# A change to a kernel

A Trainium2 kernel in raw Bass. Each change is traced through the code before it is run; then its result is given, and at the end why.

## The inputs

From the reference program:

~~~python
D_MODEL = 1024
BATCH = 1
SEQ = 512
DEPTH = 2
N_EVEN = (DEPTH + 1) // 2
N_ODD = DEPTH // 2
HG_HEADS = 4
HG_DK = 128
HG_DV = 128
HG_WIDTH = HG_HEADS * HG_DK
HG_CHUNK = 32
CV_CH = D_MODEL - HG_HEADS * HG_DV
CV_K = 31
IN_COLS = 4 * HG_WIDTH + 2 * CV_CH
POOL_WINDOWS = (2, 4, 8, 16)
POOL_GROUPS = len(POOL_WINDOWS)
POOL_CH = D_MODEL // POOL_GROUPS
MEM_LEN = 256
XA_HEADS = 4
XA_DH = D_MODEL // XA_HEADS
D_FF = -(-(8 * D_MODEL) // (3 * 256)) * 256
ALPHA = (2 * DEPTH) ** 0.25
BETA = (8 * DEPTH) ** -0.25
LN_EPS = 1e-5
RMS_EPS = 1e-6
N_A_LAYERS = DEPTH // 2
N_B_LAYERS = DEPTH - N_A_LAYERS
GLA_HEADS = 4
GLA_KEY_DIM = D_MODEL // 2
GLA_VAL_DIM = D_MODEL
GLA_HK = GLA_KEY_DIM // GLA_HEADS
GLA_HV = GLA_VAL_DIM // GLA_HEADS
GLA_GATE_RANK = 16
GLA_GATE_NORM = 16.0
GLA_CHUNK = 64
A_PROJ = 2 * GLA_KEY_DIM + 2 * GLA_VAL_DIM + GLA_GATE_RANK
SWA_HEAD_DIM = 64
SWA_Q_HEADS = D_MODEL // SWA_HEAD_DIM
SWA_GROUP = 8
SWA_KV_HEADS = SWA_Q_HEADS // SWA_GROUP
def setup_inputs(seed=0):
    out = dict(first_inputs(seed))
    for name, value in second_inputs(seed + 1).items():
        if name != "x":
            out[name + "_2"] = value
    return out
def setup_inputs(seed=0):
    import zlib
    import numpy as np
    out = dict(_drawn_inputs(seed))
    spreads = {}
    factors = {'lb_param': 4.502,
     'mem_ln_g': 8.0,
     'mem_ln_b': 3.469,
     'hg_norm_g': 8.0,
     'cv_b': 5.804,
     'cv_ln_g': 8.0,
     'cv_ln_b': 8.0,
     'pool_scale': 6.3,
     'a_onorm_2': 4.872,
     'kv_norm_2': 8.0,
     'b_sinks_2': 35.172,
     'ln_mlp_2': 3.784,
     'ln_final_2': 7.449}
    for name, (base, spread) in spreads.items():
        noise = np.random.default_rng([zlib.crc32(name.encode()), seed]).standard_normal(out[name].shape)
        drawn = base * np.exp(spread * noise) if base else spread * noise
        out[name] = __import__('jax').numpy.asarray(drawn.astype(out[name].dtype))
    for name, factor in factors.items():
        out[name] = (out[name] * factor).astype(out[name].dtype)
    return out
~~~

## The kernel

This version passes the check below. Parts that the changes do not touch are left out, as marked.

~~~python
import math
from contextlib import ExitStack
import numpy as np
import concourse.bass as bass
from concourse import mybir
F32 = mybir.dt.float32
F32R = mybir.dt.float32r
U32 = mybir.dt.uint32
ACT = mybir.ActivationFunctionType
ALU = mybir.AluOpType
AX = mybir.AxisListType
D, T, P = 1024, 512, 128
KT = D // P
TT = T // P
MEM = 256
MT = MEM // P
# ... lines 17 to 20 left out
HEADS = 4
# ... lines 22 to 30 left out
UNITS = {}
N_UNITS = 0
for _name, _n in STAGES:
    UNITS[_name] = N_UNITS
# ... lines 35 to 78 left out
FILL = {}
def plan_banks():
    used, full = [0] * 8, [0] * 8
    def fill(key, bank, unit=None):
        FILL[key] = (bank, used[bank], 0, unit, full[bank] + 1, 0)
        used[bank] += 1
        full[bank] += unit is None
    def loop(trips, units_per_trip, fills):
# ... lines 87 to 89 left out
        for key, b, unit in fills:
            FILL[key] = (b, u[b], per[b], unit, v[b] + 1, per_full[b] if unit is None else units_per_trip)
            u[b] += 1
            v[b] += unit is None
# ... lines 94 to 96 left out
    def pair(stage, j):
        n = UNITS[stage] + j
        fill((stage, j, 0), 2 * (n % 2))
        fill((stage, j, 1), 2 * (n % 2) + 1, n)
    def pairs(stage, n):
        for j in range(n):
            pair(stage, j)
    def norm(name, has_mean=True):
# ... lines 105 to 110 stand in the diff
            fill((name, "kend", h), 5)
# ... lines 112 to 129 stand in the diff
            if h >= 2:
                for d in range(2):
                    fill((name, "o", h - 2, d), 2 * (h % 2) + d)
# ... lines 133 to 138 stand in the diff
            f += [((name, tag, "g", 0), 0, None), ((name, tag, "g", 1), 1, c)]
# ... lines 140 to 144 left out
    def chunks(name, gated):
        c, k = UNITS[name], 2 if gated else 1
        for f in ups(name, "first", c, gated):
            fill(*f)
# ... lines 149 to 157 left out
        for f in downs(name, "last", c):
            fill(*f)
    pairs("ag0", 1), pairs("a0", 1), pairs("ag1", 1), pairs("f", 2)
    norm("memn")
    pairs("g", 2), pairs("a1", 1), pairs("q", 2), pairs("v", 2)
    linear_attention("hg", HG_FILLER)
    norm("cvn")
    for l in range(2):
        if l == 0:
            pairs("mixo", 4)
        else:
            for m in range(KT):
# ... lines 170 to 177 stand in the diff
            pairs(FILLER["xan0"], 2)
        chunks(f"ffn{l}", True)
        norm(f"ffnn{l}")
        if l == 0:
            pairs(FILLER["ffnn0"], 2)
    fill(("glr", 0, 0), 2 * (UNITS["glr"] % 2), UNITS["glr"])
    norm("r0", False)
    fill(("r0", "tok"), 6)
# ... lines 186 to 192 stand in the diff
    chunks("mlp0", False)
    for m in range(2):
        fill(("bias", m), 4 + m % 2)
    norm("r2", False)
    fill(("r2", "tok"), 6)
    pairs("sk", 1)
# ... lines 199 to 214 stand in the diff
    norm("fin", False)
LOOP_TRIPS = {True: (FFN_CHUNKS - 1) // 2, False: (MLP_CHUNKS - 2) // 2}
FILLER = {"mixn0": "mk1a", "xan0": "mk1b", "ffnn0": "mv1a", "mixn1": "mv1b"}
SUMMED = 2
HG_FILLER = [("mk0", j) for j in range(4)] + [("mv0", j) for j in range(4)]
SWA_ITEMS = 16
# ... lines 221 to 223 left out
class Tally:
    def __init__(self, eng, sem):
        self.eng, self.sem, self.n, self.i, self.per = eng, sem, 0, None, 0
    def step(self, ins):
        ins.then_inc(self.sem, 1)
        self.n += 1
        return self.n
    def wait(self, n=None):
# ... lines 232 to 248 left out
    "tile_ready",
# ... lines 250 to 270 left out
def build(nc, x, mem, params, consts, table, w_gk2, sinks, w, out):
    scratch = nc.dram_tensor("rel_scratch", [16, 384], F32, kind="Internal").ap()
    with ExitStack() as ctx:
        def sb(stack, name, shape, dt=F32):
            return stack.enter_context(nc.sbuf_tensor(name, shape, dt))
        def new_sem(name):
            return ctx.enter_context(nc.semaphore(name))
# ... lines 278 to 289 left out
        act_steps, dve_steps, out_stored = new_sem("act_steps"), new_sem("dve_steps"), new_sem("out_stored")
# ... lines 291 to 296 left out
        alias = ExitStack()
# ... lines 298 to 307 left out
        sq = sb(ctx, "sq", [P, 2, T])
# ... lines 309 to 332 left out
        hg = sb(mixer, "hg", [P, HEADS, T])
# ... lines 334 to 344 left out
        qf = sb(cross_mem, "qf", [P, KT, T])
        pr = sb(cross_mem, "pr", [P, 2, TT, MEM])
        pT = sb(cross_mem, "pT", [P, 2, MT, T])
# ... lines 348 to 353 left out
        ffn_mem.close()
# ... lines 355 to 359 left out
        pool_mem.close()
        first.close()
        second = ExitStack()
        mh = sb(second, "mh", [P, 2, 2, T])
# ... lines 364 to 376 stand in the diff
        wgk = sb(gla_mem, "wgk", [P, HEADS * P])
        scan64 = sb(gla_mem, "scan64", [P, T])
        gg = sb(gla_mem, "gg", [P, KT, T])
        gla_mem.close()
# ... lines 381 to 386 left out
        vt = sb(swa_mem, "vt", [P, TT * P])
# ... lines 388 to 399 left out
        def wait_full(eng, key, i=None):
            b, _, _, unit, n, per = FILL[key]
            if unit is None:
                eng.wait_ge(bank_full[b], at(i, per, n))
            else:
                eng.wait_ge(unit_used, at(i, per, unit + 1))
# ... lines 406 to 409 left out
        def wait_drained(eng, key, i=None):
            b, n, per = FILL[key][:3]
            eng.wait_ge(bank_free[b], at(i, per, n + 1))
# ... lines 413 to 418 left out
        def pair_keys(stage, n=4):
# ... lines 420 to 477 left out
        def _(pe):
# ... lines 479 to 485 left out
            def full(ins, key):
                b, _, _, unit, _, _ = FILL[key]
                ins.then_inc(bank_full[b] if unit is None else unit_used, 1)
            def weights(c, lo, n):
                return w_hi[:, c % 2, lo:lo + n], w_lo[:, c % 2, lo:lo + n]
            def tile_ready(k):
                seen.next("tile_ready")
            def xtile(k):
                return xh[:, k, :], xl[:, k, :]
            def feature_unit(stage, j, src=xtile, n=T, ready=None):
                c = UNITS[stage] + j
                pe.wait_ge(w_lo_ready, c + 1)
                for m in range(2):
                    wait_free(pe, (stage, j, m))
                for k in range(KT):
                    if ready:
                        ready(k)
                    for m in range(2):
                        last = mm3(bank((stage, j, m))[:, 0:n], weights(c, k * 256 + m * P, P), src(k), k == 0, k == KT - 1)
                        if k == KT - 1:
                            full(last, (stage, j, m))
# ... lines 507 to 541 left out
            def rms_norm_sums(name, token_major=False):
# ... lines 543 to 550 left out
                if token_major:
                    wait_free(pe, tok)
                    for t in range(TT):
                        a = slice(t * P, (t + 1) * P)
                        mm(bank(tok)[:, t:t + 1], sum_q[:, a], ones[:, 0:1], True, False)
                        for m in range(SUMMED):
                            last = mm(bank(tok)[:, t:t + 1], sq[:, m, a], ones[:, 0:1], False, m == SUMMED - 1)
# ... lines 558 to 560 left out
            def filler(stage):
                for j in range(2):
                    if stage[:2] == "mk":
                        feature_unit(stage, j, mem_src, MEM)
                    else:
                        token_unit(stage, j, mem_src, MT)
# ... lines 567 to 573 stand in the diff
                        stage, jj = filler[j]
                        if stage == "mk0":
                            feature_unit(stage, jj, mem_src, MEM)
                        else:
                            token_unit(stage, jj, mem_src, MT)
                def square_sum(h):
                    key = (name, "ssq", h)
                    seen.next("osq_ready")
                    wait_free(pe, key)
# ... lines 583 to 589 stand in the diff
                        a = slice(t * P, (t + 1) * P)
                        last = mm(bank((name, "scores", h))[:, a], k[:, h, a], q[:, h, a], True, True)
                    full(last, (name, "scores", h))
                    wait_free(pe, (name, "kend", h))
                    for t in range(TT):
# ... lines 595 to 600 stand in the diff
                    wait_drained(pe, (name, "scores", h))
                    wait_drained(pe, (name, "kend", h))
                    for d in range(dv):
                        wait_free(pe, (name, "o", h, d))
                        for t in range(TT):
                            a = slice(t * P, (t + 1) * P)
                            mm(bank((name, "o", h, d))[:, a], v_at(t, h * w_ + d * P, P), sum_x[:, a], t == 0, False)
                    def state_steps(t):
                        key = (name, "ds", h, t)
                        wait_free(pe, key)
                        for c in range(cpt):
                            if t * cpt + c == T // chunk - 1:
                                break
                            last = mm(bank(key)[:, c * w_:(c + 1) * w_], kpad[:, t, c * P:(c + 1) * P],
                                      v_at(t, h * w_, w_), True, True)
                        full(last, key)
                    def across_chunks(t):
                        wait_drained(pe, (name, "ds", h, t))
                        for c in range(t * cpt, (t + 1) * cpt):
                            if c == 0:
                                continue
                            a = slice(c * chunk, (c + 1) * chunk)
                            for d in range(dv):
                                s = (c % slots) * w_ + d * P
                                end = c == T // chunk - 1
# ... lines 626 to 646 stand in the diff
                            key = (name, "s", h, g)
                            wait_free(pe, key)
                            for t in range(2):
                                for d in range(2):
                                    f = 2 * h + d
                                    last = mm(bank(key)[:, t * MEM:(t + 1) * MEM],
                                              qf[:, f, (2 * g + t) * P:(2 * g + t + 1) * P], keys[l][:, f, :], d == 0, d == 1)
# ... lines 654 to 659 stand in the diff
                            key = (name, "o", g, d)
                            wait_free(pe, key)
                            for mt in range(MT):
                                v = mt * D + g * 2 * P + d * P
                                last = mm(bank(key)[:, :], values[l][:, v:v + P], pT[:, g % 2, mt, :], mt == 0, mt == 1)
                            full(last, key)
                    if 1 <= h <= HEADS:
                        g = h - 1
                        seen.next("p_ready")
                        for mt in range(MT):
                            key = (name, "pT", g, mt)
                            wait_free(pe, key)
                            for t in range(TT):
# ... lines 673 to 678 stand in the diff
                k_ = 2 if gate else 1
                def up(tag, c, i=None, ready=None):
                    for which in ("g", "u") if gate else ("u",):
# ... lines 682 to 684 left out
                        for k in range(KT):
                            if ready:
                                ready(k)
# ... lines 688 to 692 left out
                        ready = None
# ... lines 694 to 736 left out
            token_unit("v", 0, xtile, TT)
            token_unit("v", 1, xtile, TT)
# ... lines 739 to 741 left out
            linear_attention("hg", 32, (hq, hk, hs), kend_hg, lambda t, c, n: hv[:, t, c:c + n], henb, 1, HG_FILLER)
            def mixed_ready(k):
                if k == 3:
                    layer_norm_sums("cvn", lambda k: cacc[:, k, :], lambda k: pe.wait_ge(sem["conv_ready"], k + 1), 4)
                tile_ready(k)
            for j in range(4):
                feature_unit("mixo", j, ready=mixed_ready if j == 0 else None)
# ... lines 749 to 758 stand in the diff
                if l == 0:
                    filler(FILLER["xan0"])
                chunks(f"ffn{l}", tile_ready)
                residual_norm(f"ffnn{l}", last_down_keys(f"ffn{l}"))
                if l == 0:
                    filler(FILLER["ffnn0"])
                    c = UNITS["pool"]
                    pe.wait_ge(w_lo_ready, c + 1)
                    for m in range(KT):
                        g = m // 2
                        if m % 2 == 0:
                            seen.next("tile_ready", 2)
# ... lines 771 to 803 left out
            def tile_and_sums(name):
                def ready(k):
# ... lines 806 to 815 left out
            def kv_ready(k):
                tile_ready(k)
# ... lines 818 to 822 left out
            feature_unit("sk", 0, ytile, ready=kv_ready)
# ... lines 824 to 835 stand in the diff
                        wait_drained(pe, ("sq", hp // 2, 1))
                    for j in range(2):
                        key = ("swa", "s", it, j)
# ... lines 839 to 847 left out
                if it >= 2:
# ... lines 849 to 853 left out
                    for j in range(2):
                        wait_drained(pe, ("swa", "pT", g, j))
# ... lines 856 to 866 left out
                if 1 <= it <= SWA_ITEMS:
                    g = it - 1
                    nn = g % 2
                    for j in range(2):
                        key = ("swa", "pT", g, j)
                        seen.next("p_ready")
                        wait_free(pe, key)
                        pv = mh[:, g % 2, j, :]
# ... lines 875 to 880 stand in the diff
            rms_norm_sums("fin")
        @block.scalar
        def _(act):
# ... lines 884 to 887 left out
            def split_hi(c, i=None, per=0):
                if c >= N_UNITS:
                    return
                act.wait_ge(raw_loaded[c % 2], at(i, 8 * per, 16 * (c // 2 + 1)))
                if c >= 2:
                    act.wait_ge(unit_used, at(i, per, c - 1))
                act.activation(w_hi[:, c % 2, :], w_raw[:, c % 2, :], ACT.Copy).then_inc(w_hi_ready, 1)
# ... lines 895 to 897 left out
            def drain_pair(stage, j, dst, n=T, func=ACT.Copy, **kw):
                for m in range(2):
                    drain((stage, j, m), dst(m), bank((stage, j, m))[:, 0:n], func, **kw)
# ... lines 901 to 911 left out
            def mean_stats(name, n, count=T, split=None):
# ... lines 913 to 915 left out
                drain(key, mean[:, 0:count], bank(key)[:, 0:count], scale=1.0 / n)
# ... lines 917 to 920 left out
            def rms_stats(name):
                wait_drained(act, (name, "sq"))
                inverse_root(rstd[:, :], "rstd_ready")
            def apply_norm(param, l, then, n, stage=None):
                def copy_out(j):
                    if stage[:2] == "mk":
                        f = 4 * "ab".index(stage[3]) + 2 * j
                        drain_pair(stage, j, lambda m: mk1[:, f + m, :], MEM)
                    else:
                        f = 512 * "ab".index(stage[3]) + 256 * j
                        drain_pair(stage, j, lambda m: mv1[:, m * D + f:m * D + f + 256], MEM)
# ... lines 932 to 1005 left out
            def linear_attention(name, chunk, b_, eb, kend, kpad, scale, dv, out_tile, filler):
                def prepare(h):
                    if h == 0:
                        seen.next("b_ready", HEADS)
                    if h:
                        seen.next("kq_ready")
                        wait_full(act, (name, "kend", h - 1))
                    give(act.activation(eb[:, :], b_[:, h, :], ACT.Exp, scale=scale), "eb_ready")
                    give(act.activation(kend[:, :], b_[:, h, :], ACT.Exp, scale=-scale), "eb_ready")
                def unit(j):
                    if filler:
                        stage, jj = filler[j]
                        c = UNITS[stage] + jj
                        split_hi(c + 1)
                        if stage == "mk0":
                            drain_pair(stage, jj, lambda m: mk[:, 2 * jj + m, :], MEM)
                        else:
                            drain_pair(stage, jj, lambda m: mv[:, m * D + jj * 256:m * D + (jj + 1) * 256], MEM)
                def finish(h):
                    wait_drained(act, (name, "ssq", h))
# ... lines 1026 to 1031 left out
                for h in range(HEADS):
# ... lines 1033 to 1046 left out
                    unit(2 * h + 1)
                    for d in range(dv):
                        drain((name, "o", h, d), out_tile(h, d), bank((name, "o", h, d))[:, :])
                    for d in range(dv):
                        wait_drained(act, (name, "o", h, d))
                        last = act.activation(sq[:, 1 - d, :], out_tile(h, d), ACT.Square)
# ... lines 1053 to 1061 stand in the diff
                            key = (name, "s", h, t // 2)
                            last = act.activation(pr[:, h % 2, t, :], bank(key)[:, (t % 2) * MEM:(t % 2 + 1) * MEM], ACT.Exp,
                                                  bias=rmax[:, h % 2, t:t + 1], accum_out=rsum[:, h % 2, t:t + 1])
                            if t % 2:
                                free(last, key)
                    if h >= 2:
                        for d in range(2):
                            key = (name, "o", h - 2, d)
                            wait_full(act, key)
                            high(2 * (h - 2) + d, bank(key)[:, :])
# ... lines 1072 to 1077 stand in the diff
            split_hi(0)
            for k in range(2, KT):
# ... lines 1080 to 1086 left out
            split_hi(U + 1)
            drain_pair("ag0", 0, lambda m: sga[:, m, :], func=ACT.Sigmoid)
            split_hi(U + 2)
            split_hi(U + 3)
            drain_pair("ag1", 0, lambda m: cacc[:, 2 + m, :], func=ACT.Sigmoid)
# ... lines 1092 to 1110 left out
            drain_pair("q", 0, lambda m: hq[:, m, :])
# ... lines 1112 to 1118 left out
            drain_pair("q", 1, lambda m: hq[:, 2 + m, :])
# ... lines 1120 to 1132 left out
            for k in range(4):
                if k == 2:
                    split_hi(UNITS["mixo"] + 1)
                seen.next("zn_ready")
                steps.step(act.activation(cacc[:, k, :], cacc[:, k, :], ACT.Silu, scale=col("cv_g", k), bias=col("cv_lb", k)))
# ... lines 1138 to 1140 left out
            for l in range(2):
                act.preload_act_table_set("natural_log_exp_and_others")
# ... lines 1143 to 1153 stand in the diff
                act.preload_act_table_set("silu_and_others")
                chunks(f"ffn{l}")
                act.preload_act_table_set("natural_log_exp_and_others")
                mean_stats(f"ffnn{l}", D, split=behind(f"ffnn{l}"))
# ... lines 1158 to 1204 left out
            for j in range(4):
                split_hi(UNITS["gv"] + j + 1)
                for m in range(2):
                    key = ("gv", j, m)
                    wait_full(act, key)
                    for t in range(2):
                        tt = 2 * m + t
                        last = act.activation(gv[:, tt, j * 256:(j + 1) * 256], bank(key)[:, t * 256:(t + 1) * 256], ACT.Copy,
                                              scale=rtok[:, tt:tt + 1])
# ... lines 1214 to 1232 left out
            split_hi(UNITS["sk"] + 1)
# ... lines 1234 to 1236 left out
            split_hi(UNITS["sv"] + 1)
            seen.next("rtok_ready")
            key = ("sv", 0, 0)
            wait_full(act, key)
# ... lines 1241 to 1249 stand in the diff
                        seen.next("rowmax_ready")
                        for n in range(2):
                            lo = P if 2 * nn + n == 0 else 0
                            s_ = mh[:, it % 2, j, n * 256 + lo:(n + 1) * 256]
                            act.activation(s_, s_, ACT.Exp, bias=rmax[:, it % 2, 2 * j + n:2 * j + n + 1],
                                           accum_out=rsum[:, it % 2, 2 * j + n:2 * j + n + 1])
                        h = 2 * hp + j
                        give(act.activation(rsnk[:, it % 2, 2 * j:2 * j + 2], rmax[:, it % 2, 2 * j:2 * j + 2], ACT.Exp,
                                            bias=skb[:, h:h + 1]), "e_ready")
                if it >= 2 and it % 2:
                    hp = (it - 2) // 2
                    key = ("swa", "o", hp)
                    wait_full(act, key)
                    high(hp, bank(key)[:, :])
                if 1 <= it <= SWA_ITEMS:
                    g = it - 1
                    lo = P if g % 2 == 0 else 0
# ... lines 1267 to 1272 stand in the diff
            chunks("mlp1")
            rms_stats("fin")
        @block.vector
        def _(dve):
# ... lines 1277 to 1284 left out
            def split_lo(c, i=None, per=0):
                if c >= N_UNITS:
                    return
                dve.wait_ge(w_hi_ready, at(i, per, c + 1))
                dve.tensor_tensor(w_lo[:, c % 2, :], w_raw[:, c % 2, :], w_hi[:, c % 2, :].bitcast(F32), ALU.subtract)\
                   .then_inc(w_lo_ready, 1)
# ... lines 1291 to 1373 left out
                give(rest(k, xs[:, k, :]), "tile_ready")
# ... lines 1375 to 1381 left out
                    give(rest(k, xs[:, k, :], col(f"{gain}_g{l}", k)), "tile_ready")
# ... lines 1383 to 1435 left out
            def conv_taps(pair):
                done = [0, 0]
                for j in range(TAPS):
                    for m in range(2):
# ... lines 1440 to 1444 left out
                        else:
                            dve.wait_ge(dve_steps, done[m])
                            ins = dve.scalar_tensor_tensor(a, u, wj, a, ALU.mult, ALU.add)
                        if j < TAPS - 1:
                            done[m] = steps.step(ins)
# ... lines 1450 to 1452 left out
            conv = {"it": iter(())}
            def taps(n):
                for _ in range(n):
                    if next(conv["it"], 0) == 0:
                        return
# ... lines 1458 to 1464 stand in the diff
                    seen.next("eb_ready", 2)
                    dve.tensor_tensor(q[:, h, :], q[:, h, :], eb[:, :], ALU.mult)
                    steps.step(dve.tensor_copy(dec, eb[:, :].rearrange("p (c t) -> p c t", t=chunk)[:, :, chunk - 1]))
                    steps.step(dve.tensor_tensor(k[:, h, :], k[:, h, :], kend[:, :], ALU.mult))
                    steps.wait()
                    give(dve.tensor_tensor(kend[:, :].rearrange("p (c t) -> p c t", t=chunk),
                                           k[:, h, :].rearrange("p (c t) -> p c t", t=chunk),
                                           dec.unsqueeze(2).broadcast_to([P, nch, chunk]), ALU.mult), "kq_ready")
                def unit(j):
                    if filler:
                        stage, jj = filler[j]
                        split_lo(UNITS[stage] + jj + 1)
                def state_steps(h, t):
                    key = (name, "ds", h, t)
                    dec = hdec[:, h % 2, :]
                    wait_full(dve, key)
                    n = min(cpt, nch - 1 - t * cpt)
                    for c in range(n):
# ... lines 1483 to 1489 stand in the diff
                        else:
                            ins = dve.scalar_tensor_tensor(to, states[:, (i % slots) * w_:(i % slots + 1) * w_],
                                                           dec[:, i:i + 1], src, ALU.mult, ALU.add)
                        if c == n - 1:
                            free(ins, key)
                            wait_drained(dve, key)
                        else:
                            steps.step(ins)
                            steps.wait()
# ... lines 1499 to 1505 left out
                def outputs(h):
                    for d in range(dv):
                        give(rest(dv * h + d, out_tile(h, d)), "tile_ready")
# ... lines 1509 to 1511 left out
                for h in range(HEADS):
                    key = (name, "scores", h)
                    wait_full(dve, key)
                    free(dve.copy_predicated(sum_x[:, :].rearrange("p (t s) -> p t s", t=TT),
# ... lines 1516 to 1524 stand in the diff
                    state_steps(h, 1)
# ... lines 1526 to 1529 left out
                    taps(1)
                    state_steps(h, 2)
                    state_steps(h, 3)
                    unit(2 * h + 1)
                    taps(4)
                taps(99)
# ... lines 1536 to 1544 stand in the diff
                            wait_full(dve, key)
                            m = rmax[:, h % 2, 2 * g:2 * g + 2]
                            last = dve.reduce_max(m, bank(key)[:, :].rearrange("p (t n) -> p t n", t=2), AX.X)
                        steps.step(last)
                        steps.wait()
                        m = rmax[:, h % 2, :]
                        give(dve.tensor_scalar(m, m, -1.0, None, ALU.mult), "rowmax_ready")
                    if 1 <= h <= HEADS:
                        g = h - 1
                        wait_drained(dve, (name, "s", g, 1))
                        wait_drained(dve, (name, "s", g, 0))
                        steps.step(dve.reciprocal(rinv[:, g % 2, :], rsum[:, g % 2, :]))
                        steps.wait()
                        for t in range(TT):
                            p_ = pr[:, g % 2, t, :]
                            last = dve.tensor_scalar(p_, p_, rinv[:, g % 2, t:t + 1], None, ALU.mult)
                        give(last, "p_ready")
                    if h >= 2:
                        for d in range(2):
                            key = (name, "o", h - 2, d)
                            wait_full(dve, key)
                            free(rest(2 * (h - 2) + d, bank(key)[:, :]), key)
                    if 1 <= h <= HEADS:
# ... lines 1568 to 1573 stand in the diff
            steps.wait()
            steps.step(dve.tensor_tensor(lbm[:, :], lbm[:, :], lbp[:, 2, :], ALU.max))
            steps.wait()
            give(dve.tensor_tensor(lbs[:, :, :], lbp, lbm[:, :].unsqueeze(1).broadcast_to([P, 3, 4]), ALU.subtract), "lbd_ready")
            for k in range(2):
                give(rest(k, xs[:, k, :]), "tile_ready")
            split_lo(0)
            for k in range(2, KT):
                give(rest(k, xs[:, k, :]), "tile_ready")
            seen.next("lbe_ready")
            steps.step(dve.tensor_tensor(lbm[:, :], lbs[:, 0, :], lbs[:, 1, :], ALU.add))
# ... lines 1585 to 1605 left out
            conv["it"] = conv_taps(0)
# ... lines 1607 to 1629 left out
            conv["it"] = conv_taps(1)
# ... lines 1631 to 1651 left out
            def clear_kpad():
                taps(8)
                wait_full(dve, ("v", 1, 1))
                give(dve.memset(kend_hg, 0.0), "kpad_ready")
            linear_attention("hg", 32, hq, hk, hb, heb, henb, hmask[:, :], hs, 1, lambda h, d: hq[:, h, :],
                             lambda h, d: hg[:, h, :], lambda h, d: col("hg_g", h), HG_FILLER, clear_kpad)
# ... lines 1658 to 1660 left out
            normalise("cvn", 512, lambda k: cacc[:, k, :], 4, lambda k: give(rest(4 + k, cacc[:, k, :]), "tile_ready"), UNITS["mixo"])
            residual(pair_keys("mixo"), UNITS["mixo"], 4, True, ALPHA, first=1)
# ... lines 1663 to 1671 stand in the diff
                chunks(f"ffn{l}", True)
                if l == 0:
                    dve.memset(pa[:, :, 0:PAD], 0.0)
                    steps.step(dve.memset(pb[:, :, 0:PAD], 0.0))
# ... lines 1676 to 1702 left out
                            give(rest(k, pp[:, k, :]), "tile_ready")
# ... lines 1704 to 1767 left out
            for k in range(KT):
                give(rest(k, xs[:, k, :], col("kvn", k), yh, yl), "tile_ready")
            mean_square(("r2", "sq"), D)
            token_rstd("r2")
            for k in range(KT):
                if k == 2:
                    split_lo(UNITS["sk"] + 1)
                give(rest(k, xs[:, k, :], col("mix2_g1", k)), "tile_ready")
            seen.next("rstd_ready")
            for m in range(2):
                key = ("sk", 0, m)
                wait_full(dve, key)
                free(dve.tensor_tensor(kk[:, m, :], bank(key)[:, :], rstd[:, :], ALU.mult), key)
# ... lines 1781 to 1788 stand in the diff
                    free(dve.scalar_tensor_tensor(qv[:, 2 * j + m, :], bank(key)[:, :], 0.125, rstd[:, :], ALU.mult, ALU.mult), key)
# ... lines 1790 to 1796 stand in the diff
                        key, h = ("swa", "s", it, j), 2 * hp + j
                        s_ = mh[:, it % 2, j, :]
                        m_ = rmax[:, it % 2, 2 * j:2 * j + 2]
                        wait_full(dve, key)
                        if nn == 0:
# ... lines 1802 to 1805 left out
                            steps.step(dve.reduce_max(m_[:, 1:2], s_[:, 2 * P:], AX.X))
# ... lines 1807 to 1813 left out
                if 1 <= it <= SWA_ITEMS:
                    g = it - 1
                    for j in range(2):
                        seen.next("e_ready")
                        d_ = rinv[:, g % 2, 2 * j:2 * j + 2]
                        steps.step(dve.tensor_tensor(d_, rsum[:, g % 2, 2 * j:2 * j + 2], rsnk[:, g % 2, 2 * j:2 * j + 2], ALU.add))
                        steps.wait()
                        steps.step(dve.reciprocal(d_, d_))
# ... lines 1822 to 1827 left out
                if it >= 2 and it % 2:
# ... lines 1829 to 1834 stand in the diff
            seen.next("rstd_ready")
            chunks("mlp1", False)
            mean_square(("fin", "sq"), D)
# ... lines 1838 to 1844 left out
def pack_weights(i):
# ... lines 1846 to 1851 left out
    ab, gla, kv = i["ab_w_in"][0], i["a_w_in_2"][0], i["w_kv_2"]
# ... lines 1853 to 1917 left out
~~~

## The check

Each version is built for the chip and then run in the instruction-level simulator with its race detector on. The run must end, and the outputs must be finite and agree with the reference within bounds. A version can fail by a data race, a semaphore race, a deadlock, NaN or inf, wrong values, a read of memory that it has not written, or a refusal by the build. The simulator fills memory that was never written with NaN and refuses most reads of bytes that still belong to an earlier tile.

## Change 1, to the kernel above

~~~diff
--- before.py
+++ after.py
@@ -105,6 +105,22 @@
         if has_mean:
             fill((name, "mean"), 6)
         fill((name, "sq"), 7)
+    def gla():
+        for h in range(HEADS + 1):
+            if h:
+                fill(("gla", "ssq", h - 1), 3)
+            if h == HEADS:
+                break
+            if h == 0:
+                fill(("gla", "scores", 0), 4)
+                fill(("gla", "kend", 0), 5)
+            fill(("gla", "o", h, 0), 6)
+            fill(("gla", "o", h, 1), 7)
+            for t in range(TT):
+                fill(("gla", "ds", h, t), t)
+            if h + 1 < HEADS:
+                fill(("gla", "scores", h + 1), 4)
+                fill(("gla", "kend", h + 1), 5)
     def linear_attention(name, filler):
         for h in range(HEADS):
             fill((name, "scores", h), 4)
@@ -112,18 +128,24 @@
             if filler:
                 pair(*filler[2 * h])
             if h:
-                fill((name, "ssq", h - 1), 6 + h % 2 if name == "hg" else h % 4)
-            for d in range(1 if name == "hg" else 2):
-                fill((name, "o", h, d), 6 + h % 2 if name == "hg" else 6 + d)
+                fill((name, "ssq", h - 1), 6 + h % 2)
+            fill((name, "o", h, 0), 6 + h % 2)
             fill((name, "ds", h, 0), 4)
             fill((name, "ds", h, 1), 5)
             if filler:
                 pair(*filler[2 * h + 1])
             fill((name, "ds", h, 2), 4)
             fill((name, "ds", h, 3), 5)
-        fill((name, "ssq", HEADS - 1), 6 if name == "hg" else 0)
+        fill((name, "ssq", HEADS - 1), 6)
+    def queries_ahead(stage, step, steps):
+        for j in range(4):
+            if j >= 2:
+                step(j - 2)
+            pair(stage, j)
+        for s in range(2, steps):
+            step(s)
     def cross(name):
-        for h in range(HEADS + 2):
+        def step(h):
             if h < HEADS:
                 fill((name, "s", h, 0), 4)
                 fill((name, "s", h, 1), 5)
@@ -133,6 +155,16 @@
             if 1 <= h <= HEADS:
                 fill((name, "pT", h - 1, 0), 6)
                 fill((name, "pT", h - 1, 1), 7)
+        return step
+    def swa(it):
+        if it < SWA_ITEMS:
+            for j in range(2):
+                fill(("swa", "s", it, j), 4 + 2 * (it % 2) + j)
+        if it >= 2 and it % 2 == 0:
+            fill(("swa", "o", (it - 2) // 2), 2 + it // 2 % 2)
+        if 1 <= it <= SWA_ITEMS:
+            for j in range(2):
+                fill(("swa", "pT", it - 1, j), j)
     def ups(name, tag, c, gated):
         f = []
         if gated:
@@ -170,8 +202,7 @@
                 fill(("pool", 0, m), (4 + m) % 8, UNITS["pool"] if m == KT - 1 else None)
         norm(f"mixn{l}")
         pairs(FILLER[f"mixn{l}"], 2)
-        pairs(f"xq{l}", 4)
-        cross(f"xa{l}")
+        queries_ahead(f"xq{l}", cross(f"xa{l}"), HEADS + 2)
         pairs(f"xo{l}", 4)
         norm(f"xan{l}")
         if l == 0:
@@ -186,7 +217,7 @@
     for h in range(HEADS):
         fill(("gkz", h), 4 + h)
     pairs("gq", 2), pairs("gk", 2), pairs("gg", 4), pairs("gv", 4)
-    linear_attention("gla", None)
+    gla()
     pairs("go", 4)
     fill(("vec", 0), 4)
     norm("r1", False)
@@ -199,16 +230,7 @@
     for m in range(2, 8):
         fill(("bias", m), 4 + m % 2)
     fill(("sv", 0, 0), 2 * (UNITS["sv"] % 2), UNITS["sv"])
-    pairs("sq", 4)
-    for it in range(SWA_ITEMS + 2):
-        if it < SWA_ITEMS:
-            for j in range(2):
-                fill(("swa", "s", it, j), 4 + 2 * (it % 2) + j)
-        if it >= 2 and it % 2 == 0:
-            fill(("swa", "o", (it - 2) // 2), 2 + it // 2 % 2)
-        if 1 <= it <= SWA_ITEMS:
-            for j in range(2):
-                fill(("swa", "pT", it - 1, j), j)
+    queries_ahead("sq", swa, SWA_ITEMS + 2)
     pairs("so", 4)
     norm("r3", False)
     chunks("mlp1", False)
@@ -364,13 +386,14 @@
         kend_gla = sb(alias, "kend_gla", [P, TT, 2 * P])[:, :, :]
         alias.close()
         mhh = sb(second, "mhh", [P, 2, 2, T], F32R)
+        gs = sb(alias, "gs", [P, 8 * 2 * P])
+        alias.close()
         mhl = sb(second, "mhl", [P, 2, 2, T], F32R)
         gla_mem = ExitStack()
         gb = sb(gla_mem, "gb", [P, HEADS, T])
         gk = sb(gla_mem, "gk", [P, HEADS, T])
         gq = sb(gla_mem, "gq", [P, HEADS, T])
         gv = sb(gla_mem, "gv", [P, TT, D])
-        gs = sb(gla_mem, "gs", [P, 4 * 2 * P])
         geb = sb(gla_mem, "geb", [P, T])
         genb = sb(gla_mem, "genb", [P, T])
         gmask = sb(gla_mem, "gmask", [P, P])
@@ -567,7 +590,7 @@
             def linear_attention(name, chunk, kq, kpad, v_at, eb_kend, dv, filler):
                 q, k, kend, states = kq[0], kq[1], eb_kend, kq[2]
                 cpt = P // chunk
-                slots = 2 * cpt
+                slots = 8
                 w_ = dv * P
                 def unit(j):
                     if filler:
@@ -583,7 +606,7 @@
                     for d in range(dv):
                         last = mm(bank(key)[:, :], ones[:, :], sq[:, 1 - d, :], d == 0, d == dv - 1)
                     full(last, key)
-                for h in range(HEADS):
+                def open_head(h):
                     seen.next("kq_ready")
                     wait_free(pe, (name, "scores", h))
                     for t in range(TT):
@@ -595,6 +618,11 @@
                         a = slice(t * P, (t + 1) * P)
                         last = pe.transpose(bank((name, "kend", h))[:, a], kend[:, a], ident[:, :])
                     full(last, (name, "kend", h))
+                if not filler:
+                    open_head(0)
+                for h in range(HEADS):
+                    if filler:
+                        open_head(h)
                     unit(2 * h)
                     if h:
                         square_sum(h - 1)
@@ -626,21 +654,36 @@
                                 last = mm(bank((name, "o", h, d))[:, a], states[:, s:s + P], q[:, h, a], False, end)
                                 if end:
                                     full(last, (name, "o", h, d))
-                        if t == 1:
+                        if t == 1 and filler:
                             last.then_inc(sem["inter_done"], 1)
-                    state_steps(0)
-                    state_steps(1)
-                    unit(2 * h + 1)
-                    across_chunks(0)
-                    state_steps(2)
-                    across_chunks(1)
-                    state_steps(3)
+                    if filler:
+                        state_steps(0)
+                        state_steps(1)
+                        unit(2 * h + 1)
+                        across_chunks(0)
+                        state_steps(2)
+                        across_chunks(1)
+                        state_steps(3)
+                    else:
+                        for t in range(TT):
+                            state_steps(t)
+                        across_chunks(0)
+                        across_chunks(1)
+                        if h + 1 < HEADS:
+                            open_head(h + 1)
                     across_chunks(2)
                     across_chunks(3)
                 square_sum(HEADS - 1)
+            def queries_ahead(stage, step, steps, ready):
+                for j in range(4):
+                    if j >= 2:
+                        step(j - 2)
+                    feature_unit(stage, j, ready=ready if j == 0 else None)
+                for s in range(2, steps):
+                    step(s)
             def cross_attention(l):
                 name = f"xa{l}"
-                for h in range(HEADS + 2):
+                def step(h):
                     if h < HEADS:
                         wait_drained(pe, (f"xq{l}", h, 1))
                         for g in range(2):
@@ -654,6 +697,8 @@
                             full(last, key)
                     if h >= 2:
                         g = h - 2
+                        if l == 1 and g == 0:
+                            wait_drained(pe, ("mv1b", 1, 1))
                         for mt in range(MT):
                             wait_drained(pe, (name, "pT", g, mt))
                         for d in range(2):
@@ -673,6 +718,7 @@
                                 last = pe.transpose(bank(key)[:, t * P:(t + 1) * P],
                                                     pr[:, g % 2, t, mt * P:(mt + 1) * P], ident[:, :])
                             full(last, key)
+                return step
             def chunks(name, ready):
                 U, base, gate = UNITS[name], chunk_base[name], gated[name]
                 hh, hl = (fhh, fhl) if gate else (mhh, mhl)
@@ -749,10 +795,8 @@
             residual_norm("mixn0", pair_keys("mixo"))
             for l in range(2):
                 filler(FILLER[f"mixn{l}"])
-                for j in range(4):
-                    feature_unit(f"xq{l}", j, ready=tile_ready if j == 0 else None)
-                wait_drained(pe, ("mv0", 3, 1) if l == 0 else ("mv1b", 1, 1))
-                cross_attention(l)
+                wait_drained(pe, ("mv0", 3, 1) if l == 0 else ("mk1b", 1, 1))
+                queries_ahead(f"xq{l}", cross_attention(l), HEADS + 2, tile_ready)
                 for j in range(4):
                     feature_unit(f"xo{l}", j, ready=(lambda k: wait_drained(pe, (f"xa{l}", "o", k // 2, k % 2))) if j == 0 else None)
                 residual_norm(f"xan{l}", pair_keys(f"xo{l}"))
@@ -824,12 +868,12 @@
             for m in range(2, 8):
                 bias_tile(m)
             token_unit("sv", 0, ytile, TT, P)
-            for j in range(4):
-                feature_unit("sq", j, ready=tile_ready if j == 0 else None)
             qv = sf[:, :].rearrange("p (k t) -> p k t", k=KT)
-            wait_drained(pe, ("sk", 0, 1))
-            wait_drained(pe, ("sv", 0, 0))
-            for it in range(SWA_ITEMS + 2):
+            def swa(it):
+                if it == 0:
+                    wait_drained(pe, ("sk", 0, 1))
+                if it == 2:
+                    wait_drained(pe, ("sv", 0, 0))
                 if it < SWA_ITEMS:
                     hp, nn = it // 2, it % 2
                     if nn == 0:
@@ -875,6 +919,7 @@
                         for s_ in range(1 if nn == 0 else 0, 4):
                             last = pe.transpose(bank(key)[:, s_ * P:(s_ + 1) * P], pv[:, s_ * P:(s_ + 1) * P], ident[:, :])
                         full(last, key)
+            queries_ahead("sq", swa, SWA_ITEMS + 2, tile_ready)
             for j in range(4):
                 feature_unit("so", j, ready=(lambda k: wait_drained(pe, ("swa", "o", k))) if j == 0 else None)
             chunks("mlp1", tile_and_sums("r3"))
@@ -1053,9 +1098,17 @@
                         if d == dv - 1:
                             give(last, "osq_ready")
                 finish(HEADS - 1)
+            def queries_ahead(split, drain_unit, step, steps):
+                for j in range(4):
+                    split(j)
+                    if j >= 2:
+                        step(j - 2)
+                    drain_unit(j)
+                for s in range(2, steps):
+                    step(s)
             def cross_attention(l):
                 name = f"xa{l}"
-                for h in range(HEADS + 2):
+                def step(h):
                     if h < HEADS:
                         seen.next("rowmax_ready")
                         for t in range(TT):
@@ -1072,6 +1125,7 @@
                     if 1 <= h <= HEADS:
                         key = (name, "pT", h - 1, 0)
                         drain(key, pT[:, (h - 1) % 2, 0, :], bank(key)[:, :])
+                return step
             act.wait_ge(x_loaded[0], 16)
             for k in range(2):
                 high(k, xs[:, k, :])
@@ -1143,11 +1197,9 @@
                 mean_stats(f"mixn{l}", D, split=behind(f"mixn{l}"))
                 stage = FILLER[f"mixn{l}"]
                 apply_norm("mix", l, high_of_xs, UNITS[stage], stage)
-                for j in range(4):
-                    if j:
-                        split_hi(UNITS[f"xq{l}"] + j + 1)
-                    drain_pair(f"xq{l}", j, lambda m: qf[:, 2 * j + m, :], scale=0.0625)
-                cross_attention(l)
+                queries_ahead(lambda j: j and split_hi(UNITS[f"xq{l}"] + j + 1),
+                              lambda j: drain_pair(f"xq{l}", j, lambda m: qf[:, 2 * j + m, :], scale=0.0625),
+                              cross_attention(l), HEADS + 2)
                 residual(pair_keys(f"xo{l}"), UNITS[f"xo{l}"], 4, f"xan{l}")
                 stage = FILLER.get(f"xan{l}")
                 apply_norm("xa", l, high_of_xs, UNITS[stage or f"ffn{l}"], stage)
@@ -1241,9 +1293,7 @@
             for t in range(TT):
                 last = act.activation(vt[:, t * P:(t + 1) * P], bank(key)[:, t * P:(t + 1) * P], ACT.Copy, scale=rtok[:, t:t + 1])
             free(last, key)
-            for j in range(4):
-                split_hi(UNITS["sq"] + j + 1)
-            for it in range(SWA_ITEMS + 2):
+            def swa(it):
                 if it < SWA_ITEMS:
                     hp, nn = it // 2, it % 2
                     for j in range(2):
@@ -1267,6 +1317,7 @@
                     for j in range(2):
                         key = ("swa", "pT", g, j)
                         drain(key, spT[:, g % 2, j, lo:T], bank(key)[:, lo:T])
+            queries_ahead(lambda j: split_hi(UNITS["sq"] + j + 1), lambda j: None, swa, SWA_ITEMS + 2)
             residual(pair_keys("so"), UNITS["so"], 4, None)
             late_high("mlp2", 1, ("so", 3, 1))
             rms_stats("r3")
@@ -1458,7 +1509,7 @@
             def linear_attention(name, chunk, q, k, b_, eb, kend, mask, states, dv, out_tile, gate_at, gain_at, filler, after_first=None):
                 cpt = P // chunk
                 nch = T // chunk
-                slots = 2 * cpt
+                slots = 8
                 w_ = dv * P
                 def prepare(h):
                     dec = hdec[:, h % 2, 0:nch]
@@ -1483,7 +1534,7 @@
                         i = t * cpt + c
                         src = bank(key)[:, c * w_:(c + 1) * w_]
                         to = states[:, ((i + 1) % slots) * w_:((i + 1) % slots + 1) * w_]
-                        if t == 2 and c == n - 1:
+                        if t == 2 and c == n - 1 and nch > slots:
                             seen.next("inter_done")
                         if i == 0:
                             ins = dve.tensor_copy(to, src)
@@ -1516,9 +1567,10 @@
                                              mask.bitcast(U32).unsqueeze(1).broadcast_to([P, TT, P]),
                                              bank(key)[:, :].rearrange("p (t s) -> p t s", t=TT)), key)
                     unit(2 * h)
-                    taps(5)
+                    taps(2)
                     if h:
                         mean_square((name, "ssq", h - 1), w_)
+                    taps(3)
                     state_steps(h, 0)
                     if h:
                         normed(h - 1)
@@ -1536,9 +1588,17 @@
                 mean_square((name, "ssq", HEADS - 1), w_)
                 normed(HEADS - 1)
                 outputs(HEADS - 1)
+            def queries_ahead(split, drain_unit, step, steps):
+                for j in range(4):
+                    split(j)
+                    if j >= 2:
+                        step(j - 2)
+                    drain_unit(j)
+                for s in range(2, steps):
+                    step(s)
             def cross_attention(l):
                 name = f"xa{l}"
-                for h in range(HEADS + 2):
+                def step(h):
                     if h < HEADS:
                         for g in range(2):
                             key = (name, "s", h, g)
@@ -1568,6 +1628,7 @@
                         key = (name, "pT", h - 1, 1)
                         wait_full(dve, key)
                         free(dve.tensor_copy(pT[:, (h - 1) % 2, 1, :], bank(key)[:, :]), key)
+                return step
             dve.wait_ge(prm_loaded, 16)
             lbp = prm[:, COL["lb"]:COL["lb"] + 12].rearrange("p (r h) -> p r h", r=3)
             steps.step(dve.tensor_tensor(lbm[:, :], lbp[:, 0, :], lbp[:, 1, :], ALU.max))
@@ -1663,9 +1724,7 @@
             for l in range(2):
                 stage = FILLER[f"mixn{l}"]
                 normalise(f"mixn{l}", D, xs_at, KT, rest_of_xs, UNITS[stage], stage)
-                for j in range(1, 4):
-                    split_lo(UNITS[f"xq{l}"] + j + 1)
-                cross_attention(l)
+                queries_ahead(lambda j: j and split_lo(UNITS[f"xq{l}"] + j + 1), lambda j: None, cross_attention(l), HEADS + 2)
                 residual(pair_keys(f"xo{l}"), UNITS[f"xo{l}"], 4, True, ALPHA)
                 stage = FILLER.get(f"xan{l}")
                 normalise(f"xan{l}", D, xs_at, KT, rest_of_xs, UNITS[stage or f"ffn{l}"], stage)
@@ -1781,8 +1840,7 @@
             split_lo(UNITS["sv"] + 1)
             qv = sf[:, :].rearrange("p (k t) -> p k t", k=KT)
             wait_full(dve, ("bias", 7))
-            for j in range(4):
-                split_lo(UNITS["sq"] + j + 1)
+            def scaled_queries(j):
                 for m in range(2):
                     key = ("sq", j, m)
                     wait_full(dve, key)
@@ -1790,7 +1848,7 @@
             dve.wait_ge(sinks_loaded, 16)
             for m in range(8):
                 wait_drained(dve, ("bias", m))
-            for it in range(SWA_ITEMS + 2):
+            def swa(it):
                 if it < SWA_ITEMS:
                     hp, nn = it // 2, it % 2
                     for j in range(2):
@@ -1829,6 +1887,7 @@
                     hp = (it - 2) // 2
                     key = ("swa", "o", hp)
                     free(rest(hp, bank(key)[:, :]), key)
+            queries_ahead(lambda j: split_lo(UNITS["sq"] + j + 1), scaled_queries, swa, SWA_ITEMS + 2)
             residual(pair_keys("so"), UNITS["so"], 4, False)
             late_rest("mlp2", 1)
             mean_square(("r3", "sq"), D)
~~~

### Trace

1. Hunks in order.
- `plan_banks`: new `gla()` fills (scores 4, kend 5, o 6/7, ds t in bank t, ssq in 3). `linear_attention` fills become hg only.
- `queries_ahead` fills: steps 0 and 1 go between query pairs 1/2 and 2/3, for `cross` and `swa`.
- SBUF: `gs` doubles to 8 slots, leaves `gla_mem` and lies under `mhl`.
- PE: `slots = 8`; `open_head(h + 1)` before the last two `across_chunks`; `inter_done` only with a filler; memory and sk/sv waits moved.
- ACT and DVE: matching `queries_ahead`; DVE also moves `mean_square` between `taps(2)` and `taps(3)`, and takes `inter_done` only if `nch > slots`.

2. `gs` space. Does 8 x 2 x 128 fp32 fit under `mhl`? `gs` is 2048 x 4 = 8192 bytes per partition; `mhl` is 2 x 2 x 512 x 4 = 8192. `gs` is entered after `mhh`, then `alias.close()` releases it and `mhl` takes the same range exactly. `kend_gla` (4096 bytes) lies under `mhh` (8192), a disjoint range. `gla_mem` shrinks by 4096 bytes, so the tensors after `gv` slide down. Their DMA loads are in lines left out, so a changed overlap with an earlier phase cannot be excluded from the print.

3. Lifetime of `gs` against `mhl`. First write is DVE `state_steps(0, 0)` after `wait_full(dve, ("gla","ds",0,0))`. Last read is PE `across_chunks(3)` of head 3. The printed user of `mhl` is `hh, hl = (fhh, fhl) if gate else (mhh, mhl)` in `chunks`. `mlp0` comes after the go units and r1, whose inputs are the GLA outputs, and PE matmuls complete in order, as the Trainium skill states on its TensorE page. An overwrite during GLA is not shown.

4. Slots. hg: chunk 32, cpt 4, old slots 8, so nothing changes; nch 16 > 8, DVE still consumes `inter_done`, and PE still increments since the filler is present: four and four. GLA: chunk 64, cpt 2, nch 8, and neither side touches `inter_done`. State i goes to slot i + 1: i = 0 writes slot 1, i = 3 slot 4, i = 6 slot 7. Chunk c reads slot c, 1 to 7. No slot is reused inside a head.
Can head 1 overwrite slot 1 while head 0 reads it? DVE waits for ds(1,0), which PE issues after `across_chunks(3)` of head 0. Ordered.

5. GLA bank order. PE: scores0/kend0, o0 in 6/7, ds(0,0..3) in 0..3, scores1/kend1, then head 1: ssq0 in 3, o1, ds(1,*). The plan for h = 0 then h = 1 gives the same per-bank order. At the end the plan fills ssq(3) at h == 4 and breaks; PE ends with `square_sum(HEADS - 1)`. Bank 3 alternates ds(h,3), ssq(h), both consumed by DVE in that order. The last `state_steps(3)` breaks at chunk 7 after one matmul, so `last` exists. The four ds groups sit in separate banks from the open o groups, and scores/kend in 4/5 as well; no accumulation group is cleared by another.

6. Does opening head h + 1 before `across_chunks(2)` of head h deadlock? PE waits there for `kq_ready` of h + 1, so ACT and DVE must prepare before needing o(h). ACT drains o(h) late in iteration h; its `prepare` calls are left out. The old order constrains them: `hdec[:, h % 2, 0:nch]` is double-buffered, and ACT's prepare waits `("kend", h - 1)` full, both signs of preparation one head ahead. DVE's needs before o(h), namely ds(h,0..3), are all issued by PE before the open. If preparation is one head ahead, no cycle forms; the print supports this without showing it.

7. Buffers of the early open. `kpad` of head h + 1 is drained after kend(h+1) is full, behind all four ds(h) reads on PE. `sum_x` is rewritten by DVE after scores(h+1) is full, behind PE's o(h) reads of it. Scores and kend banks wait free on head h's drains, already awaited by PE through `wait_drained`. Query slices are indexed by head. `kpad` and `sum_x` close on PE order plus the full semaphore.

8. Cross attention. PE: xq0, xq1, step 0, xq2, step 1, xq3, steps 2 to 5; the plan has the same sequence. Step 0 needs xq0 drained: ACT has done that at j = 0. With U the first unit, ACT at j = 2 does `split_hi(U + 3)`, waiting `unit_used >= U + 2`, met by xq1, which PE issues before step 0. DVE `split_lo(U + 3)` follows. At j = 3 ACT needs xq2, issued before PE step 1.
PE step 1 waits for bank 4/5 (freed by ACT step 0) and `p_ready` from DVE step 1, whose `split_lo(U + 4)` depends on ACT after xq2. xq3 needs xq1's banks, drained at j = 1, and w_lo for U + 3, split at j = 2. No cycle. `high(...)` on xh starts in step 2, after o(0) full and so after xq3 on PE.

9. Moved memory waits. Layer 0 waits mv0, produced in hg. Layer 1 now waits `("mk1b", 1, 1)`, filled at xan0 and drained by ACT behind mk1a; ACT is strict FIFO. Values need mv1b: the wait stands before o of g == 0, ahead of `values[l]`. All key and value reads are covered.

10. Sliding window. Could the pT banks 0/1 clash with query pairs? The plan order is sq0, sq1, swa(0), sq2, swa(1), sq3. If `UNITS["sq"]` is even, pT(0) follows sq2 in 0/1, drained by DVE `scaled_queries(2)` before its swa(1). If odd, sq3 follows pT(0), drained by ACT in swa(1). Both directions progress, and full counts agree since PE issues the same order.
Step it = 4 needs sq1, it = 12 sq3, through `wait_drained(pe, ("sq", hp // 2, 1))`. o first appears at it = 2 behind the sv wait; sk is awaited at it = 0. ACT writes xh by `high` at it = 3, after sq3.

11. DVE order there. The sinks and bias waits now precede the queries. PE issues bias 2..7 before sv and sq, so those tiles do not hang on sq results; the draining lines are left out. `wait_full(dve, ("bias", 7))` was before sq already. The nested `swa` sets hp, nn and g inside its printed branches, and at it = 16 and 17 the printed branches set what they use.

12. `taps(2)`, `mean_square`, `taps(3)`: conv steps wait on absolute `dve_steps` counts, so extra steps between raise the count only on completed earlier instructions. ssq(h-1) needs PE work placed before the scores-drained wait, and scores are already freed. Closed.

13. Weighing. The riskiest new access is the early `open_head(h + 1)` together with eight-slot `gs` under `mhl`. It closes on one slot per chunk, full semaphores behind PE order, and `mlp0` coming after GLA. Remaining doubt lies in left-out preparation lines and shifted `gla_mem` addresses. No printed line gives a fault; the forecast is a pass.

Verdict before the run: it passes the check (chance of passing: 83 in 100).

### Result

The version passed the check.

## Why change 1 passed

A near version failed with a data race:

~~~text
RaceCondition: Single-core race (core 0)
WRITE(gs) without proper synchronization with prior op READ(gs) which is PE instruction #6841, but this WRITE is only synchronized with PE instructions through #6839.
Prior Instruction I-5339 :  PE Matmult wait:S[bank_free0]>=58 out=[dt.float32@bank6_set+64:[[512, 128], [1, 64]]] in=[dt.float32@gq_set+64:[[2048, 128], [1, 64]], dt.float32@gs_set+256:[[1024, 128], [1, 128]]] start_tensor_calc=False stop_tensor_calc=False tile_size=(128, 128) tile_position=(0, 0) 
[cut]
~~~

From that version to this one:

~~~diff
--- before.py
+++ after.py
@@ -387,4 +387,6 @@
         alias.close()
         mhh = sb(second, "mhh", [P, 2, 2, T], F32R)
+        gs = sb(alias, "gs", [P, 8 * 2 * P])
+        alias.close()
         mhl = sb(second, "mhl", [P, 2, 2, T], F32R)
         gla_mem = ExitStack()
@@ -393,5 +395,4 @@
         gq = sb(gla_mem, "gq", [P, HEADS, T])
         gv = sb(gla_mem, "gv", [P, TT, D])
-        gs = sb(gla_mem, "gs", [P, 4 * 2 * P])
         geb = sb(gla_mem, "geb", [P, T])
         genb = sb(gla_mem, "genb", [P, T])
@@ -590,5 +591,5 @@
                 q, k, kend, states = kq[0], kq[1], eb_kend, kq[2]
                 cpt = P // chunk
-                slots = 2 * cpt
+                slots = 8
                 w_ = dv * P
                 def unit(j):
@@ -654,5 +655,5 @@
                                 if end:
                                     full(last, (name, "o", h, d))
-                        if t == 1:
+                        if t == 1 and filler:
                             last.then_inc(sem["inter_done"], 1)
                     if filler:
@@ -1509,5 +1510,5 @@
                 cpt = P // chunk
                 nch = T // chunk
-                slots = 2 * cpt
+                slots = 8
                 w_ = dv * P
                 def prepare(h):
@@ -1534,5 +1535,5 @@
                         src = bank(key)[:, c * w_:(c + 1) * w_]
                         to = states[:, ((i + 1) % slots) * w_:((i + 1) % slots + 1) * w_]
-                        if t == 2 and c == n - 1:
+                        if t == 2 and c == n - 1 and nch > slots:
                             seen.next("inter_done")
                         if i == 0:
~~~

The fragile place is the state ring of the GLA heads. PE now runs `state_steps(t)` for all four `t` before `across_chunks(0)`. DVE may therefore start each state update once its ds group is full, while PE has read no state yet. `slots = 8` on both engines, with `gs` at `[P, 8 * 2 * P]`, keeps this right: states i = 0 to 6 go to slots 1 to 7, each read by one chunk, so no slot is written twice in a head.

The near version kept `slots = 2 * cpt`, which is 4. There i = 4 goes to slot 5 % 4 = 1, the slot that chunk 1 reads. Its `inter_done` wait sits at `t == 2 and c == n - 1`, i = 5, so it guards the rewrites of slots 2 and 3 (i = 5 and 6) but not that of slot 1. The message fits: the read is `gs_set+256`, slot 1, into `bank6_set+64`, chunk 1 of d = 0. The write is ordered only through #6839, and the read is #6841. The writer is likely the i = 4 update; the message does not name it.

In the older order ds(2) was issued after `across_chunks(0)`, so its full count protected slot 1. Between heads, ds(h + 1, 0) follows `across_chunks(3)` on PE. The deciding rule comes from the code; that matmuls complete in program order comes from the Trainium skill's TensorE page.

On a chip. No chip run of this version is shown, and a pass in the simulator leaves that open.

The trace in hindsight. The forecast was right. Step 4 decided it: slots 1 to 7 are each written once in a head, and the next head's first write waits for ds issued after `across_chunks(3)`. It did not show that four slots would fail under the new order, but its reason closes exactly that risk. Step 2 (shifted `gla_mem` addresses), step 3 (other users of `mhl`), step 6 (when DVE and ACT prepare the next head) and step 11 (what drains the bias tiles) rested partly on left-out lines. The pass settles those doubts for the simulator run.

To carry over. When a producer's inputs are issued ahead of the consumer's reads, list which ring slot each write takes and which earlier read its semaphores still cover. Either every slot must have one write per round, with the next round's writes ordered behind this round's reads, or each reuse needs a wait that covers the earlier read of that same slot.
